# A change to a kernel

A Trainium2 kernel in raw Bass. Each change is traced through the code before it is run; then its result is given, and at the end why.

## The inputs

From the reference program:

~~~python
D_MODEL = 1024
BATCH = 1
SEQ = 512
DEPTH = 1
DEC_BATCH = 1
DEC_SEQ = 64
PAST_LEN = 128
CHUNK = 64
H_M = 4
HD_M = 128
D_M = H_M * HD_M
CONV_W = 4
H_FOX = 8
HD_FOX = 64
D_FOX = H_FOX * HD_FOX
FOX_BLOCK = 128
H_MEM = 4
HD_MEM = 128
D_MEM = H_MEM * HD_MEM
N_MEM = 256
N_BRANCH = 3
SPLIT_SIZES = (D_M, D_M, D_M, D_M, H_M, H_M, D_FOX, D_FOX, D_FOX, H_FOX, D_MEM, N_BRANCH * D_MODEL)
N_IN = 4 * D_M + 2 * H_M + 3 * D_FOX + H_FOX + D_MEM + N_BRANCH * D_MODEL
PEER_HEADS = 8
PEER_DQ = 256
N_KEYS = 128
N_EXPERTS = N_KEYS * N_KEYS
PEER_TOPK = 16
PEER_BLOCK = 256
EPS = 1e-6
kernel_name = 'hybrid_mlstm_fox_peer_stream'
~~~

The reference program's inputs, by name, type and shape:

~~~text
x_prompt: float32 [1, 512, 1024]
x_sample: float32 [1, 64, 1024]
mem_prompt: float32 [1, 256, 1024]
cache_fox_k: float32 [1, 1, 128, 8, 64]
cache_fox_v: float32 [1, 1, 128, 8, 64]
cache_fox_lf: float32 [1, 1, 128, 8]
state_mlstm_c: float32 [1, 1, 4, 128, 128]
state_mlstm_n: float32 [1, 1, 4, 128]
state_mlstm_m: float32 [1, 1, 4]
state_conv: float32 [1, 1, 3, 1024]
cache_mem_k: float32 [1, 1, 256, 4, 128]
cache_mem_v: float32 [1, 1, 256, 4, 128]
norm_mix: float32 [1, 1024]
w_in: float32 [1, 1024, 7184]
conv_w: float32 [1, 4, 1024]
conv_b: float32 [1, 1024]
b_m_i: float32 [1, 4]
b_m_f: float32 [1, 4]
norm_m_head: float32 [1, 512]
b_fox_f: float32 [1, 8]
norm_mem: float32 [1, 1024]
w_mem_kv: float32 [1, 1024, 1024]
w_up_m: float32 [1, 512, 1024]
w_up_f: float32 [1, 512, 1024]
w_up_c: float32 [1, 512, 1024]
w_out: float32 [1, 1024, 1024]
norm_ffn: float32 [1, 1024]
peer_wq: float32 [1, 1024, 2048]
peer_keys: float32 [1, 8, 2, 128, 128]
peer_u: float32 [1, 16384, 1024]
peer_v: float32 [1, 16384, 1024]
norm_final: float32 [1024]
~~~

## The kernel

This version passes the check below. Parts that the changes do not touch are left out, as marked.

~~~python
from contextlib import ExitStack
import concourse.bass as bass
from concourse import mybir
F32 = mybir.dt.float32
BF16 = mybir.dt.bfloat16
U32 = mybir.dt.uint32
ALU = mybir.AluOpType
ACT = mybir.ActivationFunctionType
AX = mybir.AxisListType
P = 128
D = 1024
KT = D // P
TP, TS = 512, 64
T = TP + TS
HALF = T // 2
NTT = 5
NMEM = 256
PAST = 128
HM, HF, HC = 4, 8, 4
FD = 64
NB = 3
EPS = 1e-6
NPH = 8
NKEY = 128
TOPK = 16
NHC = NPH * 2
NCH = 128
# ... lines 28 to 48 stand in the diff
NBLK = T // TBLK
GT = 4
BODY = RING
# ... lines 52 to 56 left out
N_MD, N_MA = 13, 13
def attention_items():
    items = [("fox", 2 * hp + hh, qi) for hp in range(HF // 2) for qi in range(NTT) for hh in range(2)]
    return items + [("mem", h, qi) for h in range(HC) for qi in range(NTT)]
def out_slot(kind, h):
    return h // 2 if kind == "fox" else 4 + h
def columns(kind, qi):
    if kind == "mem":
        return NMEM
    return (qi + 1) * P if qi < 4 else PAST + TS
def scale_of(kind):
    return FD ** -0.5 if kind == "fox" else 128 ** -0.5
# ... lines 69 to 74 stand in the diff
        BASE = (nc.sbuf_base + 63) // 64 * 64
        used = [BASE]
        def place(name, offset, shape, dt):
            return nc.alloc_sbuf_tensor_at(name, shape, dt, offset=offset)
# ... lines 79 to 86 left out
        def sem(name):
            return ctx.enter_context(nc.semaphore(name))
        ps = ctx.enter_context(nc.psum_tensor("ps", [P, 8, 512], F32))
        xT = sb("xT", [P, KT, T], F32)
        act_hi = sb("act_hi", [P, KT, T], BF16)
        act_lo = sb("act_lo", [P, KT, T], BF16)
        raw = sb("raw", [P, RAW, 1024], F32)
        w_hi = sb("w_hi", [P, RING, 1024], BF16)
        w_lo = sb("w_lo", [P, RING, 1024], BF16)
        par = sb("par", [P, N_PAR], F32)
        ones = sb("ones", [P, P], F32)
        ident = sb("ident", [P, P], F32)
# ... lines 99 to 102 left out
        epsb = sb("epsb", [P, 1], F32)
        oneb = sb("oneb", [P, 1], F32)
        ARENA = used[0]
        proj = place("proj", ARENA, [P, 24, T], F32)
        proj_b = place("proj_b", ARENA, [P, 24, 2, T], BF16)
# ... lines 108 to 114 left out
        mv = sb("mv", [P, NTT, 512], F32)
        fv = sb("fv", [P, NTT, 512], F32)
        qz = place("qz", V0, [P, 2, 2, T], F32)
        mg_hi = place("mg_hi", V0, [P, KT, T], BF16)
        mg_lo = place("mg_lo", V0 + KT * T * 2, [P, KT, T], BF16)
# ... lines 120 to 125 left out
        kpast = sb("kpast", [P, HF // 2, PAST], F32)
        vpast = sb("vpast", [P, 512], F32)
        W0 = used[0]
        wk = sb("wk", [P, 5, T], F32)
        R0 = used[0]
        lsig = sb("lsig", [40, T], F32)
        m_row = sb("m_row", [4, T], F32)
        nM = sb("nM", [4, T], F32)
# ... lines 134 to 139 stand in the diff
        sm = sb("sm", [P, 2, TS], F32)
        ws = sb("ws", [P, 8], F32)
        c0 = sb("c0", [P, HM, P], F32)
        n0 = sb("n0", [P, HM], F32)
        m0b = sb("m0b", [P, HM], F32)
        m0 = sb("m0", [4, 1], F32)
        xs = place("xs", W0 + 2 * T * 4, [P, KT, 3 + TS], F32)
        assert used[0] <= nc.sbuf_usable_end, used[0] - nc.sbuf_usable_end
        S = place("S", ARENA, [P, NTT, NHC, NKEY], F32)
# ... lines 149 to 180 left out
        Hb = sb("Hb", [P, 2, GRP, T], F32)
        wb = sb("wb", [P, 2, T], F32)
        fin_sq = sb("fin_sq", [P, KT, T], F32)
# ... lines 184 to 189 stand in the diff
        keys_in = sem("keys_in")
        consts, filled = sem("consts"), sem("filled")
        n_sq, n_ssq, n_rms, n_inv = sem("n_sq"), sem("n_ssq"), sem("n_rms"), sem("n_inv")
        n_scaled, n_hi, n_lo = sem("n_scaled"), sem("n_hi"), sem("n_lo")
        t_evac, nat_evac = sem("t_evac"), sem("nat_evac")
        row_dve, row_act, c_turned, cS_ready = sem("row_dve"), sem("row_act"), sem("c_turned"), sem("cS_ready")
        xs_ready, conv_step, conv_y, conv_done = sem("xs_ready"), sem("conv_step"), sem("conv_y"), sem("conv_done")
        early_out, late_out, conv_out = sem("early_out"), sem("late_out"), sem("conv_out")
        m_bc, m_s, m_arg, m_exp, m_mask = sem("m_bc"), sem("m_s"), sem("m_arg"), sem("m_exp"), sem("m_mask")
        m_sw, m_acc, m_act, m_dve, m_ssq = sem("m_sw"), sem("m_acc"), sem("m_act"), sem("m_dve"), sem("m_ssq")
        m_kt, m_st = sem("m_kt"), sem("m_st")
        q_apart, cum_zero = sem("q_apart"), sem("cum_zero")
# ... lines 202 to 209 stand in the diff
        b_col, b_hot, b_prod, b_evac, b_written = (
            sem("b_col"), sem("b_hot"), sem("b_prod"), sem("b_evac"), [sem("b_written0"), sem("b_written1")])
        h_written = [sem("h_written0"), sem("h_written1")]
        gh_in = [sem("gh_in0"), sem("gh_in1")]
        gelu_done, w_mul, w_hi_done, w_lo_done = sem("gelu_done"), sem("w_mul"), sem("w_hi_done"), sem("w_lo_done")
        v_ready, acc_done = sem("v_ready"), sem("acc_done")
        y_out = sem("y_out")
        items = attention_items()
# ... lines 218 to 297 left out
        def _(act):
# ... lines 299 to 324 left out
            def high_half(n, k, load_count=None):
                act.wait_ge(raw_loaded[k % RAW], load_count)
                act.activation(w_hi[:, k % RING, :], raw[:, k % RAW, :], ACT.Copy).then_inc(hi_ready, 1)
            def high_unit(n):
                if n >= RING:
                    act.wait_ge(unit_used, n - RING + 1)
                high_half(n, n, 16 * (n // RAW + 1))
# ... lines 332 to 342 left out
            root(1, wk[:, 1, :].rearrange("p (a b) -> p a b", a=2), ps[:, 0:2, 0:HALF])
            for n in range(RAW, RING):
                high_unit(n)
            high(1, mix_h, act_hi)
# ... lines 347 to 383 stand in the diff
            act.dma_start(o["m_p"], m_row[:, TP - 1:TP]).then_inc(late_out, 16)
# ... lines 385 to 390 stand in the diff
                    rows = P if j < 4 else TS
                    act.wait_ge(m_arg, q + 1)
                    buf = wk[0:rows, j % 2, 0:n]
                    act.activation(buf, buf, ACT.Exp).then_inc(m_exp, 1)
                    if j == 0:
                        act.wait_ge(m_bc, h + 1)
                        act.activation(sm[:, 0, :], ps[:, 3, 0:TS], ACT.Exp, bias=m0b[:, h:h + 1]).then_inc(m_act, 1)
                        act.activation(wk[:, 2, 0:TP], ps[:, 4, :], ACT.Exp, scale=-1.0).then_inc(m_act, 1)
                        act.activation(wk[:, 2, TP:T], ps[:, 3, TS:2 * TS], ACT.Exp, scale=-1.0).then_inc(m_act, 1)
                        act.wait_ge(m_dve, N_MD * h + 1)
# ... lines 401 to 422 stand in the diff
                act.wait_ge(a_tr, i + 1)
                if i >= 2:
                    act.wait_ge(a_pv, i - 1)
                dst = wk[:, 2 + i % 2, 0:512]
                if qi < 4:
                    act.activation(dst[:, 0:nb * P], ps[:, 2 + i % 2, 0:nb * P], ACT.Copy).then_inc(a_pt, 1)
                elif kind == "mem":
                    act.activation(dst.rearrange("p (b t) -> p b t", b=4)[:, 0:2, 0:TS],
                                   ps[:, 2 + i % 2, :].rearrange("p (b t) -> p b t", b=4)[:, 0:2, 0:TS],
                                   ACT.Copy).then_inc(a_pt, 1)
                else:
                    act.activation(dst[:, 0:TS], ps[:, 2 + i % 2, 0:TS], ACT.Copy)
                    act.activation(dst[0:TS, P:P + TS], ps[0:TS, 2 + i % 2, P:P + TS], ACT.Copy).then_inc(a_pt, 1)
            def out_high(i):
                kind, h, qi = items[i]
# ... lines 438 to 446 stand in the diff
                act.wait_ge(a_neg, i + 1)
                if i >= 2:
                    act.wait_ge(a_tr, i - 1)
                act.activation(wk[0:n, i % 2, 0:cols], ps[0:n, i % 2, 0:cols], ACT.Exp,
                               bias=st[0:n, i % 2, 0:1], scale=scale_of(kind),
# ... lines 452 to 491 stand in the diff
            act.dma_start(keys[:, :, :], a["keysT"]).then_inc(keys_in, 16)
            root(2, wk[:, 1, :].rearrange("p (a b) -> p a b", a=2), ps[:, 4:6, 0:HALF])
            high(2, proj[:, 8:8 + KT, :], act_hi)
            for q in range(NHC):
                n = U_WQ + q
                act.wait_ge(unit_used, n + 1)
# ... lines 498 to 573 left out
        def _(dve):
            def norm(i, x, col, rs, h, hi, lo):
# ... lines 576 to 578 left out
                for k in range(KT + 1):
                    if k < KT:
                        dve.scalar_tensor_tensor(out=h[:, k, :], in0=x[:, k, :], scalar=par[:, col + k:col + k + 1],
                                                 in1=rs, op0=ALU.mult, op1=ALU.mult).then_inc(n_scaled, 1)
                    if k and hi is not None:
                        dve.wait_ge(n_hi, KT * i + k)
                        dve.tensor_tensor(lo[:, k - 1, :], h[:, k - 1, :], hi[:, k - 1, :], ALU.subtract).then_inc(n_lo, 1)
            dve.wait_ge(par_in, 16)
            norm(0, mem_x, C_MEM, wk[:, 0, 0:NMEM], mem_h, mem_hi, mem_lo)
            norm(1, xT, C_MIX, wk[:, 1, :], mix_h, act_hi, act_lo)
# ... lines 589 to 599 stand in the diff
            dve.wait_ge(xs_ready, 1)
            step = 0
            for c in range(KT):
                y = wk[:, 3 + c % 2, :]
                w = [par[:, C_CW + 8 * j + c:C_CW + 8 * j + c + 1] for j in range(4)]
                if c >= 2:
                    dve.wait_ge(conv_done, c - 1)
                dve.tensor_scalar(y, proj[:, c, :], w[3], par[:, C_CB + c:C_CB + c + 1], ALU.mult,
                                  ALU.add).then_inc(conv_step, 1)
                step += 1
                for j in range(1, 4):
# ... lines 611 to 613 left out
                    last = dve.scalar_tensor_tensor(out=y[:, TP:T], in0=xs[:, c, 3 - j:3 - j + TS], scalar=w[3 - j],
# ... lines 615 to 623 left out
            two = lambda x: x.rearrange("p (a b) -> p a b", a=2)
# ... lines 625 to 651 left out
            for h in range(HM):
# ... lines 653 to 665 left out
                def weigh(j):
# ... lines 667 to 669 left out
                    buf = wk[0:rows, j % 2, :]
# ... lines 671 to 678 left out
                dve.wait_ge(m_act, N_MA * h + 1)
                dve.tensor_tensor(sm[:, 1, :], sm[:, 0, :], proj[:, MQ + h, TP:T], ALU.mult).then_inc(m_dve, 1)
# ... lines 681 to 683 left out
                        argument(j + 2)
                dve.wait_ge(m_act, N_MA * h + 8)
                dve.tensor_tensor(wk[:, 3, :], wk[:, 3, :], wk[:, 2, :], ALU.max).then_inc(m_dve, 1)
# ... lines 687 to 694 stand in the diff
                dve.scalar_tensor_tensor(out=wk[:, 4, :], in0=wk[:, 4, :], scalar=par[:, C_HEAD + h:C_HEAD + h + 1],
                                         in1=wk[:, 2, :], op0=ALU.mult, op1=ALU.mult).then_inc(m_dve, 1)
                dve.wait_ge(m_dve, md + 8)
                dve.wait_ge(m_act, N_MA * h + 12)
# ... lines 699 to 707 stand in the diff
                dve.tensor_tensor(proj_b[:, MO + h, 1, :], wk[:, 4, :], proj_b[:, MO + h, 0, :],
                                  ALU.subtract).then_inc(m_dve, 1)
                dve.wait_ge(m_st, h + 1)
                dve.tensor_copy(proj[:, MQ + h, 0:P + 1], ps[:, 2, 0:P + 1]).then_inc(m_dve, 1)
                dve.scalar_tensor_tensor(out=proj[:, MQ + h, 256:256 + P], in0=c0[:, h, :], scalar=ws[:, 5:6],
                                         in1=ps[:, 2, 256:256 + P], op0=ALU.mult, op1=ALU.add)
                dve.scalar_tensor_tensor(out=proj[:, MQ + h, 384:385], in0=n0[:, h:h + 1], scalar=ws[:, 5:6],
                                         in1=ps[:, 2, 384:385], op0=ALU.mult, op1=ALU.add).then_inc(m_dve, 1)
            def maxima(i):
                kind, h, qi = items[i]
                n, cols = P if qi < 4 else TS, columns(kind, qi)
# ... lines 719 to 721 left out
                dve.reduce_max(st[0:n, i % 2, 3:4], ps[0:n, i % 2, 0:cols], AX.X).then_inc(a_max, 1)
                dve.wait_ge(a_max, i + 1)
                dve.tensor_scalar(st[0:n, i % 2, 0:1], st[0:n, i % 2, 3:4], -scale_of(kind), None,
                                  ALU.mult).then_inc(a_neg, 1)
            def out_low(i):
                kind, h, qi = items[i]
# ... lines 728 to 737 stand in the diff
                    last = dve.tensor_copy(qz[rows, hp % 2, hh, :], proj[rows, FQ + hp, :])
                last.then_inc(q_apart, 1)
            dve.memset(qz[FD:P, :, 0, :], 0.0)
# ... lines 741 to 744 left out
            for i in range(len(items)):
                kind, h, qi = items[i]
                n, cols = P if qi < 4 else TS, columns(kind, qi)
# ... lines 748 to 754 left out
                dve.tensor_scalar(wk[0:n, i % 2, 0:cols], wk[0:n, i % 2, 0:cols], st[0:n, i % 2, 2:3], None,
                                  ALU.mult).then_inc(a_norm, 1)
                if i >= 2:
                    out_low(i - 2)
            out_low(len(items) - 2)
# ... lines 760 to 784 stand in the diff
                                  ALU.add).then_inc(x2_ready, 1)
            dve.wait_ge(x2_ready, KT)
            norm(2, xT, C_FFN, wk[:, 1, :], proj[:, 8:8 + KT, :], act_hi, act_lo)
# ... lines 788 to 917 left out
        def _(pe):
# ... lines 919 to 925 left out
            def tile(slot, rhs_hi, rhs_lo, bank, kts=KT, width=P, c0_=0, n=HALF, halves=2, ready=None):
                for k in range(kts):
                    if ready is not None:
                        pe.wait_ge(n_lo, ready + k + 1)
                    col = k * width + c0_
                    for w, x in ((w_hi, rhs_hi), (w_hi, rhs_lo), (w_lo, rhs_hi)):
                        for half in range(halves):
                            last = pe.matmul(ps[:, bank + half, 0:n], w[:, slot, col:col + P],
                                             x(k)[:, half * n:(half + 1) * n],
                                             start=(k == 0 and w is w_hi and x is rhs_hi),
                                             stop=(k == kts - 1 and w is w_lo))
                return last
            def natural(first, u, hi, lo, frames, banks):
                n = first + u
                pe.wait_ge(lo_ready, n + 1)
                for (f0, nf), bank in zip(frames, banks):
                    for k2 in range(2):
                        k = 2 * u + k2
                        for x, w in ((hi, w_hi), (lo, w_hi), (hi, w_lo)):
                            last = pe.matmul(ps[0:nf, bank, :], x[:, k, f0:f0 + nf],
# ... lines 946 to 948 left out
            a_hi, a_lo = (lambda k: act_hi[:, k, :]), (lambda k: act_lo[:, k, :])
            pe.wait_ge(consts, 8)
            sums(0, mem_sq, [ps[:, 4, 0:NMEM]], NMEM)
            sums(1, mix_sq, [ps[:, 0, 0:HALF], ps[:, 1, 0:HALF]], HALF)
            pe.wait_ge(n_rms, 2)
            for q in range(N_MEMK):
                pe.wait_ge(lo_ready, q + 1)
                if q >= 2:
                    pe.wait_ge(t_evac, q - 1)
                tile(q % RING, lambda k: mem_hi[:, k, :], lambda k: mem_lo[:, k, :], 2 * (q % 2), n=NMEM,
                     halves=1, ready=None if q else 0).then_inc(unit_used, 1)
# ... lines 960 to 982 stand in the diff
            last.then_inc(c_turned, 1)
            pe.wait_ge(row_dve, 16)
            pe.wait_ge(cS_ready, 2)
            pe.wait_ge(conv_done, KT)
            pe.wait_ge(small_in, 9 * 16)
            for h in range(HM):
                pick = ident[0:4, h:h + 1].broadcast_to((4, P))
                qT, kT = proj[:, MQ + h, :], proj[:, MK + h, :]
# ... lines 991 to 996 left out
                def scores(j):
# ... lines 998 to 1000 left out
                    if j < 4:
                        pe.matmul(ps[:, j % 2, 0:TP - P * j], kT[:, P * j:P * (j + 1)], qT[:, P * j:TP],
# ... lines 1003 to 1033 stand in the diff
                        pe.matmul(ps[:, 2, col:col + (P if col == 0 else 1)], wk[:, 0, P * j:P * (j + 1)], rhs(j),
                                  start=(j == 0), stop=(j == 3))
                pe.matmul(ps[:, 2, 256:256 + P], wk[0:TS, 1, 0:P], mv[0:TS, 4, P * h:P * (h + 1)], start=True, stop=True)
                pe.matmul(ps[:, 2, 384:385], wk[0:TS, 1, 0:P], ones[0:TS, 0:1], start=True, stop=True).then_inc(m_st, 1)
            def att_scores(i):
                kind, h, qi = items[i]
                n, cols = P if qi < 4 else TS, columns(kind, qi)
                out = ps[0:n, i % 2, 0:cols]
# ... lines 1042 to 1060 left out
            def att_values(i):
                kind, h, qi = items[i]
                n, cols = P if qi < 4 else TS, columns(kind, qi)
# ... lines 1064 to 1067 left out
                for b, (s0, ns) in enumerate(blocks):
                    last = pe.transpose(ps[0:ns, 2 + i % 2, b * P:b * P + n], wk[0:n, i % 2, s0:s0 + ns], ident[0:n, 0:n])
                last.then_inc(a_tr, 1)
            def att_out(i):
                kind, h, qi = items[i]
                n, cols = P if qi < 4 else TS, columns(kind, qi)
# ... lines 1074 to 1080 left out
                for b, (s0, ns) in enumerate(blocks):
                    if kind == "mem":
                        v = (mvN if qi < 4 else vc)[:, b, P * h:P * (h + 1)]
                    elif qi < 4:
                        v = fv[:, b, FD * h:FD * (h + 1)]
                    else:
                        v = vpast[:, FD * h:FD * (h + 1)] if b == 0 else fv[0:TS, 4, FD * h:FD * (h + 1)]
                    last = pe.matmul(ps[r0:r0 + rows, 4 + x % 2, 0:n], v, wk[0:ns, 2 + i % 2, b * P:b * P + n],
                                     start=(b == 0), stop=(b == len(blocks) - 1))
# ... lines 1090 to 1124 stand in the diff
                if j >= 2:
                    pe.wait_ge(x2_ready, j - 1)
                tile(n % RING, lambda k: mg_hi[:, k, :], lambda k: mg_lo[:, k, :], 2 * (j % 2)).then_inc(unit_used, 1)
            sums(2, proj[:, 0:KT, :], [ps[:, 4, 0:HALF], ps[:, 5, 0:HALF]], HALF)
            def key_scores(q):
# ... lines 1130 to 1132 left out
                for t in range(NTT):
                    n = P if t < 4 else TS
                    bank, col = (4 + 2 * (q % 2), t * P) if t < 4 else (5 + 2 * (q % 2), 0)
                    last = pe.matmul(ps[0:n, bank, col:col + NKEY], qr[:, q % 2, t * P:t * P + n], keys[:, q, :],
# ... lines 1137 to 1225 left out
def kernel(**x):
# ... lines 1227 to 1234 left out
    def tiles(w, width=P):
        k, c = w.shape
        return w.reshape(k // P, P, c // width, width).transpose(2, 1, 0, 3).reshape(c // width, P, -1)
    def pairs(w):
        return w.reshape(4, 2, P, 512).transpose(0, 2, 1, 3).reshape(4, P, 1024)
    w_in = x["w_in"][0]
    bounds = np.cumsum([0, 512, 512, 512, 512, HM, HM, 512, 512, 512, HF, 512, NB * D])
    mq, mk, mv, mo, mi, mf, fq, fk, fv, ff, cq, gates = [w_in[:, s:e] for s, e in zip(bounds[:-1], bounds[1:])]
    small = np.zeros((D, P), f32)
    small[:, 0:HM], small[:, 32:32 + HF], small[:, 64:64 + HM] = mf, ff, mi
# ... lines 1245 to 1258 stand in the diff
    for col, name in ((C_MIX, "norm_mix"), (C_FFN, "norm_ffn"), (C_FIN, "norm_final"), (C_MEM, "norm_mem")):
        par[:, col:col + KT] = channels(x[name].reshape(-1))
    par[:, C_HEAD:C_HEAD + HM] = channels(x["norm_m_head"][0])
    par[:, C_CW:C_CW + 32] = x["conv_w"][0].reshape(4, KT, P).transpose(2, 0, 1).reshape(P, 32)
    par[:, C_CB:C_CB + KT] = channels(x["conv_b"][0])
    par[0:HM, C_ZB], par[32:32 + HF, C_ZB], par[64:64 + HM, C_IB] = x["b_m_f"][0], x["b_fox_f"][0], x["b_m_i"][0]
# ... lines 1265 to 1292 left out
    y, fk = rows(r["y"]), rows(r["fk"])
# ... lines 1294 to 1307 left out
    return tuple(np.ascontiguousarray(v) for v in out)
~~~

## The check

Each version is built for the chip and then run in the instruction-level simulator with its race detector on. The run must end, and the outputs must be finite and agree with the reference within bounds. A version can fail by a data race, a semaphore race, a deadlock, NaN or inf, wrong values, a read of memory that it has not written, or a refusal by the build. The simulator fills memory that was never written with NaN and refuses most reads of bytes that still belong to an earlier tile. The race detector takes semaphore waits and drains, with what follows from them, as order. Queue order serves between TensorE's matmuls and transposes, except in the row-tile case below; on another engine it does not order a compute instruction's write after an earlier compute instruction's read, whatever the distance. It also counts as data races, when nothing orders them, two engines on one PSUM bank and 32-partition quadrant, reads included; two matmuls from different row tiles of one tiling mode into one bank and quadrant; and two Pool instructions in which different Q7 cores both read or both write the same 16 partitions, the cores being counted from each operand's start partition. A wait on an engine's compute instruction covers its earlier compute instructions. Most reads of SBUF or PSUM bytes last written under another tensor's name are refused, padding included.

## Change 1, to the kernel above

~~~diff
--- before.py
+++ after.py
@@ -28,21 +28,27 @@
 GRP = 4
 NG = NCH // GRP
 SQRT_HM = 128 ** -0.5
-N_MEMK, N_MEMV, N_T, N_MV, N_FV, N_SMALL = 4, 4, 24, 4, 4, 1
+N_MEMK, N_MEMV, N_T, N_SMALL, N_MV, N_FV = 4, 4, 8, 1, 4, 4
 U_MEMV = N_MEMK
 U_T = U_MEMV + N_MEMV
-U_MV = U_T + N_T
+U_SMALL = U_T + N_T
+U_MV = U_SMALL + N_SMALL
 U_FV = U_MV + N_MV
-U_SMALL = U_FV + N_FV
-U_MERGE = U_SMALL + N_SMALL
+U_FILL = U_FV + N_FV
 N_JP = 4
-N_PER_JP = NB + 2 * NB
-U_OUT = U_MERGE + N_JP * N_PER_JP
+N_PROJ, N_GATE = 16, N_JP * 2 * NB
+U_MERGE = U_FILL + N_PROJ + N_GATE
+U_OUT = U_MERGE + N_JP * NB
 U_WQ = U_OUT + KT
 U_PEER = U_WQ + NHC
 U_V = U_PEER + NCH
 RAW, RING = 4, 8
 MQ, MK, FQ, FK, CQ, MO = 0, 4, 8, 12, 16, 20
+FILL_SLOTS = [MO + k for k in range(4)] + [FQ + k for k in range(12)]
+PRE_TILES = 4
+PIECE = 8
+H_PIECES = (N_PROJ - PRE_TILES) * 6 // HM
+GATE_SLOTS = 8
 C_MIX, C_FFN, C_FIN, C_MEM, C_HEAD, C_CW, C_CB, C_ZB, C_IB = 0, 8, 16, 24, 32, 36, 68, 76, 77
 N_PAR = 78
 TBLK = 96
@@ -69,6 +75,15 @@
 def out_index(i):
     nf = HF * NTT
     return i // 2 if i < nf else nf // 2 + i - nf
+def gate_pieces(i):
+    n, total = (HF + HC) * NTT, 6 * N_GATE
+    return range(6 * N_PROJ + total * i // n, 6 * N_PROJ + total * (i + 1) // n)
+def gate_halves(i):
+    return [p // 3 for p in gate_pieces(i) if p % 3 == 2]
+def acc_slot(j):
+    return CQ + j % 4
+def merged_count(j):
+    return 4 * (j // 2) + 3 + j % 2
 def program(nc, a, o):
     ctx = ExitStack()
     with ctx:
@@ -134,6 +149,7 @@
         cum = sb("cum", [P, 704], F32)
         c_row = sb("c_row", [4, T], F32)
         cS = sb("cS", [P, NTT, HM], F32)
+        stage = place("stage", R0, [P, 2, T], F32)
         zrow = place("zrow", W0, [40, T], F32)
         trow = place("trow", W0 + 2304, [40, T], F32)
         st = sb("st", [P, 2, 4], F32)
@@ -184,6 +200,7 @@
         fin_y = sb("fin_y", [P, KT, T], F32)
         gd = nc.dram_tensor("gd", (NBLK, P, NCH, TBLK), F32, kind="Internal").ap()
         hd = nc.dram_tensor("hd", (NCH, P, T), F32, kind="Internal").ap()
+        gz = nc.dram_tensor("gz", (N_GATE, P, T), F32, kind="Internal").ap()
         raw_loaded = [sem(f"raw_loaded{i}") for i in range(RAW)]
         hi_ready, lo_ready, unit_used = sem("hi_ready"), sem("lo_ready"), sem("unit_used")
         mem_in, x_in, par_in, small_in, cw_in = sem("mem_in"), sem("x_in"), sem("par_in"), sem("small_in"), sem("cw_in")
@@ -202,8 +219,11 @@
         a_sc, a_max, a_neg, a_exp = sem("a_sc"), sem("a_max"), sem("a_neg"), sem("a_exp")
         a_rcp, a_norm, a_tr, a_pt = sem("a_rcp"), sem("a_norm"), sem("a_tr"), sem("a_pt")
         a_pv, a_oh, a_ol = sem("a_pv"), sem("a_oh"), sem("a_ol")
-        g_ready, g_evac, g_prod, g_acc, g_mhi, g_mlo = (
-            sem("g_ready"), sem("g_evac"), sem("g_prod"), sem("g_acc"), sem("g_mhi"), sem("g_mlo"))
+        g_ready, g_sig, g_prod, g_acc, g_mhi, g_mlo = (
+            sem("g_ready"), sem("g_sig"), sem("g_prod"), sem("g_acc"), sem("g_mhi"), sem("g_mlo"))
+        fill_half, fill_evac = sem("fill_half"), sem("fill_evac")
+        gate_out = [sem("gate_out0"), sem("gate_out1")]
+        gate_in = [sem(f"gate_in{i}") for i in range(GATE_SLOTS)]
         x2_ready = sem("x2_ready")
         q_evac, s_ready, s_evac = sem("q_evac"), sem("s_ready"), sem("s_evac")
         tk, tk_exp, tk_turned, soft, paired = sem("tk"), sem("tk_exp"), sem("tk_turned"), sem("soft"), sem("paired")
@@ -347,37 +367,58 @@
             for n in range(RING, RING + U_T):
                 high_unit(n)
             act.activation(mvN[:, :, :], ps[:, 4:6, :], ACT.Copy).then_inc(nat_evac, 1)
-            with act.Fori(0, N_T // RING) as i:
-                for k in range(RING):
-                    act.wait_ge(unit_used, i * RING + U_T + k + 1)
-                    high_half(None, U_T + k, i * 32 + 16 * ((U_T + RING + k) // RAW + 1))
+            for n in range(U_T, U_T + N_T):
+                high_unit(n + RING)
             act.wait_ge(t_evac, N_MEMK + N_T)
             act.dma_start(o["conv_p"], proj[:, 0:KT, TP - 3:TP]).then_inc(conv_out, 16)
             act.dma_start(o["conv_s"], proj[:, 0:KT, T - 3:T]).then_inc(conv_out, 16)
-            act.dma_start(o["fk"], proj[:, FK:FK + 4, :]).then_inc(early_out, 16)
             act.dma_start(o["memk"], mkT[:, :, :]).then_inc(early_out, 16)
             act.wait_ge(nat_evac, 1)
             act.dma_start(o["memv"], mvN[:, :, :]).then_inc(early_out, 16)
-            for first, buf in ((U_MV, mv), (U_FV, fv)):
+            high_unit(U_SMALL + RING)
+            def silu(c):
+                act.wait_ge(conv_y, c + 1)
+                act.activation(proj[:, c, :], wk[:, 3 + c % 2, :], ACT.Silu).then_inc(conv_done, 1)
+            for first, buf, convs in ((U_MV, mv, range(0, 4)), (U_FV, fv, range(4, 7))):
                 for n in range(first, first + 4):
                     high_unit(n + RING)
-                if buf is fv:
-                    act.wait_ge(conv_out, 2 * 16)
-                    for c in range(KT):
-                        act.wait_ge(conv_y, c + 1)
-                        act.activation(proj[:, c, :], wk[:, 3 + c % 2, :], ACT.Silu).then_inc(conv_done, 1)
+                act.wait_ge(conv_out, 2 * 16)
+                for c in convs:
+                    silu(c)
                 act.activation(buf[:, 0:4, :], ps[:, 4:8, :], ACT.Copy).then_inc(nat_evac, 1)
                 act.activation(buf[0:TS, 4, :], ps[0:TS, 2 if buf is mv else 3, :], ACT.Copy).then_inc(nat_evac, 1)
-            high_unit(U_SMALL + RING)
+            silu(7)
             act.wait_ge(nat_evac, 5)
             act.dma_start(o["fv_p"], fv[:, 0:4, :]).then_inc(early_out, 16)
             act.dma_start(o["fv_s"], fv[0:TS, 4, :]).then_inc(early_out, 16)
+            def fill_out(f):
+                t, half = f // 2, f % 2
+                if half:
+                    act.wait_ge(unit_used, U_FILL + t + 1)
+                else:
+                    act.wait_ge(fill_half, t + 1)
+                cols = slice(half * HALF, (half + 1) * HALF)
+                g = t - N_PROJ
+                if g < 0:
+                    dst = proj[:, FILL_SLOTS[t], cols]
+                else:
+                    dst = stage[:, g % 2, cols]
+                    if g >= 2 and not half:
+                        act.wait_ge(gate_out[g % 2], g // 2 * 16)
+                act.activation(dst, ps[:, 6 + half, 0:HALF], ACT.Copy).then_inc(fill_evac, 1)
+                if half:
+                    if g >= 0:
+                        act.wait_ge(fill_evac, f + 1)
+                        act.dma_start(gz[g], stage[:, g % 2, :]).then_inc(gate_out[g % 2], 16)
+                    high_unit(U_FILL + t + RING)
             act.wait_ge(row_dve, 2)
             act.activation(trow[:, :], zrow[:, :], ACT.Abs).then_inc(row_act, 1)
             act.wait_ge(row_act, 1)
             act.activation(trow[:, :], trow[:, :], ACT.Exp, scale=-1.0).then_inc(row_act, 1)
             act.wait_ge(row_act, 2)
             act.activation(trow[:, :], trow[:, :], ACT.Ln, bias=oneb[0:40, 0:1]).then_inc(row_act, 1)
+            for f in range(2 * PRE_TILES):
+                fill_out(f)
             act.wait_ge(row_dve, 16)
             act.dma_start(o["lf_p"], lsig[32:40, 0:TP]).then_inc(late_out, 16)
             act.dma_start(o["lf_s"], lsig[32:40, TP:T]).then_inc(late_out, 16)
@@ -385,6 +426,7 @@
             act.dma_start(o["m_s"], m_row[:, T - 1:T]).then_inc(late_out, 16)
             act.wait_ge(small_in, 9 * 16)
             for h in range(HM):
+                f0 = 2 * PRE_TILES + h * (H_PIECES // 3)
                 for j in range(5):
                     q = 5 * h + j
                     n = TP - P * j if j < 4 else TS
@@ -401,22 +443,28 @@
                         act.activation(ws[:, 0:4], cS[:, 0:4, h], ACT.Exp, bias=ws[:, 6:7]).then_inc(m_act, 1)
                         act.activation(ws[0:TS, 4:5], cS[0:TS, 4, h:h + 1], ACT.Exp, bias=ws[0:TS, 7:8]).then_inc(m_act, 1)
                         act.activation(ws[:, 5:6], m0b[:, h:h + 1], ACT.Exp, bias=ws[:, 7:8]).then_inc(m_act, 1)
+                        fill_out(f0)
+                    if j in (2, 3):
+                        fill_out(f0 + j - 1)
                 act.wait_ge(m_acc, 5 * h + 5)
-                act.activation(wk[:, 3, 0:TP], ps[:, 6, :], ACT.Abs).then_inc(m_act, 1)
-                act.activation(wk[:, 3, TP:T], ps[:, 7, TS:2 * TS], ACT.Abs).then_inc(m_act, 1)
+                act.activation(wk[:, 3, 0:TP], ps[:, 5, :], ACT.Abs).then_inc(m_act, 1)
+                act.activation(wk[:, 3, TP:T], ps[:, 3, 320:320 + TS], ACT.Abs).then_inc(m_act, 1)
+                fill_out(f0 + 3)
                 act.wait_ge(m_dve, N_MD * h + 6)
                 act.activation(wk[:, 2, :], wk[:, 4, :], ACT.Square).then_inc(m_act, 1)
+                fill_out(f0 + 4)
                 act.wait_ge(m_ssq, h + 1)
                 act.activation(wk[:, 2, 0:TP], ps[:, 0, :], ACT.Sqrt, bias=epsb[:, 0:1], scale=1.0 / P).then_inc(m_act, 1)
-                act.activation(wk[:, 2, TP:T], ps[:, 1, 0:TS], ACT.Sqrt, bias=epsb[:, 0:1], scale=1.0 / P).then_inc(m_act, 1)
+                act.activation(wk[:, 2, TP:T], ps[:, 3, 384:384 + TS], ACT.Sqrt, bias=epsb[:, 0:1], scale=1.0 / P).then_inc(m_act, 1)
                 act.activation(wk[:, 3, :], proj[:, MO + h, :], ACT.Sigmoid).then_inc(m_act, 1)
                 act.wait_ge(m_dve, N_MD * h + 9)
                 act.activation(proj_b[:, MO + h, 0, :], wk[:, 4, :], ACT.Copy).then_inc(m_act, 1)
+                fill_out(f0 + 5)
             act.wait_ge(m_dve, N_MD * HM)
             act.dma_start(o["cn_p"], proj[:, 0:HM, 0:P + 1]).then_inc(late_out, 16)
             act.dma_start(o["cn_s"], proj[:, 0:HM, 256:256 + P + 1]).then_inc(late_out, 16)
-            act.wait_ge(late_out, 6 * 16)
-            act.wait_ge(early_out, 5 * 16)
+            act.wait_ge(fill_evac, 2 * N_PROJ)
+            act.dma_start(o["fk"], proj[:, FK:FK + 4, :]).then_inc(early_out, 16)
             def copy_turned(i):
                 kind, h, qi = items[i]
                 nb = (qi + 1 if qi < 4 else 2) if kind == "fox" else 2
@@ -438,9 +486,13 @@
                 if kind == "fox" and h % 2 == 0:
                     return
                 slot, n = out_slot(kind, h), P if qi < 4 else TS
+                if i == 1:
+                    act.wait_ge(late_out, 6 * 16)
                 act.wait_ge(a_pv, i + 1)
                 act.activation(proj_b[:, slot, 0, qi * P:qi * P + n], ps[:, 4 + out_index(i) % 2, 0:n],
                                ACT.Copy).then_inc(a_oh, 1)
+            def load_gate(r):
+                act.dma_start(proj[:, FQ + r % GATE_SLOTS, :], gz[r]).then_inc(gate_in[r % GATE_SLOTS], 16)
             for i in range(len(items)):
                 kind, h, qi = items[i]
                 n, cols = P if qi < 4 else TS, columns(kind, qi)
@@ -452,40 +504,41 @@
                                accum_out=st[0:n, i % 2, 1:2]).then_inc(a_exp, 1)
                 if i >= 1:
                     copy_turned(i - 1)
+                    for f in gate_halves(i - 1):
+                        fill_out(f)
                 if i >= 2:
                     out_high(i - 2)
+                if i == HF * NTT + 6:
+                    act.wait_ge(early_out, 5 * 16)
+                    act.wait_ge(a_pv, HF * NTT)
+                    for b in range(2):
+                        act.wait_ge(gate_out[b], GATE_SLOTS // 2 * 16)
+                    for r in range(GATE_SLOTS):
+                        load_gate(r)
             copy_turned(len(items) - 1)
+            for f in gate_halves(len(items) - 1):
+                fill_out(f)
             out_high(len(items) - 2)
             out_high(len(items) - 1)
-            for jp in range(N_JP):
-                for u in range(N_PER_JP):
-                    n = U_MERGE + jp * N_PER_JP + u
-                    if u < NB:
-                        for j2 in range(2):
-                            r = jp * 12 + 2 * u + j2
-                            if j2:
-                                act.wait_ge(unit_used, n + 1)
-                            else:
-                                act.wait_ge(g_ready, jp * NB + u + 1)
-                            if jp:
-                                act.wait_ge(g_prod, 6 * (jp - 1) + 3 * j2 + u + 1)
-                            act.activation(proj[:, 8 + 2 * u + j2, :].rearrange("p (a b) -> p a b", a=2),
-                                           ps[:, 2 * (r % 2):2 * (r % 2) + 2, 0:HALF], ACT.Copy).then_inc(g_evac, 1)
-                    else:
-                        r = jp * 12 + 6 + (u - NB)
-                        m = jp * 6 + (u - NB)
-                        act.wait_ge(unit_used, n + 1)
-                        if m >= 2:
-                            act.wait_ge(g_prod, m - 1)
-                        act.activation(proj[:, 14 + m % 2, :].rearrange("p (a b) -> p a b", a=2),
-                                       ps[:, 2 * (r % 2):2 * (r % 2) + 2, 0:HALF], ACT.Sigmoid).then_inc(g_evac, 1)
-                    high_unit(n + RING)
-                    if u >= NB and (u - NB) % NB == 0 and jp * 2 + (u - NB) // NB > 0:
-                        j = jp * 2 + (u - NB) // NB - 1
-                        act.wait_ge(g_acc, 2 * (j + 1))
-                        act.activation(mg_hi[:, j, :], proj[:, 16 + j % 2, :], ACT.Copy).then_inc(g_mhi, 1)
-            act.wait_ge(g_acc, 2 * KT)
-            act.activation(mg_hi[:, KT - 1, :], proj[:, 16 + (KT - 1) % 2, :], ACT.Copy).then_inc(g_mhi, 1)
+            for b in range(2):
+                act.wait_ge(gate_out[b], N_GATE // 2 * 16)
+            def merged_high(j):
+                act.wait_ge(g_acc, merged_count(j))
+                act.activation(mg_hi[:, j, :], proj[:, acc_slot(j), :], ACT.Copy).then_inc(g_mhi, 1)
+            for r in range(N_GATE):
+                gate = proj[:, FQ + r % GATE_SLOTS, :]
+                act.wait_ge(gate_in[r % GATE_SLOTS], 16 * (r // GATE_SLOTS + 1))
+                act.activation(gate, gate, ACT.Sigmoid).then_inc(g_sig, 1)
+                if r >= 2 and r + GATE_SLOTS - 2 < N_GATE:
+                    act.wait_ge(g_prod, r - 1)
+                    load_gate(r + GATE_SLOTS - 2)
+                if r % 2:
+                    high_unit(U_MERGE + r // 2 + RING)
+                if r % 6 == 1 and r > 6:
+                    for j2 in range(2):
+                        merged_high((r // 6 - 1) * 2 + j2)
+            for j in range(KT - 2, KT):
+                merged_high(j)
             for n in range(U_OUT, U_WQ):
                 high_unit(n + RING)
             square(xT, proj[:, 0:KT, :], lambda k: (x2_ready, k + 1))
@@ -589,11 +642,10 @@
             for q in range(N_MEMK):
                 dve.wait_ge(unit_used, q + 1)
                 dve.tensor_copy(mkT[:, q, :], ps[:, 2 * (q % 2), 0:NMEM]).then_inc(t_evac, 1)
-            with dve.Fori(0, N_T // RING) as i:
-                for k in range(RING):
-                    dve.wait_ge(unit_used, i * RING + U_T + k + 1)
-                    dve.tensor_copy(proj[:, bass.ds(i * RING + k, 1), :].rearrange("p o (a b) -> p (o a) b", a=2),
-                                    ps[:, 2 * (k % 2):2 * (k % 2) + 2, 0:HALF]).then_inc(t_evac, 1)
+            for k in range(N_T):
+                dve.wait_ge(unit_used, U_T + k + 1)
+                dve.tensor_copy(proj[:, k, :].rearrange("p (a b) -> p a b", a=2),
+                                ps[:, 2 * (k % 2):2 * (k % 2) + 2, 0:HALF]).then_inc(t_evac, 1)
             dve.wait_ge(t_evac, N_MEMK + N_T)
             dve.wait_ge(cw_in, 16)
             dve.tensor_copy(xs[:, :, 3:3 + TS], proj[:, 0:KT, TP:T]).then_inc(xs_ready, 1)
@@ -687,8 +739,8 @@
                 dve.wait_ge(m_dve, md + 3)
                 dve.reciprocal(wk[:, 3, :], wk[:, 3, :]).then_inc(m_dve, 1)
                 dve.wait_ge(m_dve, md + 4)
-                dve.tensor_tensor(wk[:, 4, 0:TP], ps[:, 5, :], wk[:, 3, 0:TP], ALU.mult).then_inc(m_dve, 1)
-                dve.tensor_tensor(wk[:, 4, TP:T], ps[:, 7, 0:TS], wk[:, 3, TP:T], ALU.mult).then_inc(m_dve, 1)
+                dve.tensor_tensor(wk[:, 4, 0:TP], ps[:, 4, :], wk[:, 3, 0:TP], ALU.mult).then_inc(m_dve, 1)
+                dve.tensor_tensor(wk[:, 4, TP:T], ps[:, 3, 256:256 + TS], wk[:, 3, TP:T], ALU.mult).then_inc(m_dve, 1)
                 dve.wait_ge(m_act, N_MA * h + 11)
                 dve.reciprocal(wk[:, 2, :], wk[:, 2, :]).then_inc(m_dve, 1)
                 dve.wait_ge(m_dve, md + 7)
@@ -699,9 +751,9 @@
                 dve.tensor_tensor(wk[:, 4, :], wk[:, 4, :], wk[:, 3, :], ALU.mult).then_inc(m_dve, 1)
                 dve.wait_ge(m_kt, h + 1)
                 for j in range(4):
-                    dve.tensor_scalar(wk[:, 0, j * P:(j + 1) * P], ps[:, 4, j * P:(j + 1) * P], ws[:, j:j + 1], SQRT_HM,
+                    dve.tensor_scalar(wk[:, 0, j * P:(j + 1) * P], ps[:, 1, j * P:(j + 1) * P], ws[:, j:j + 1], SQRT_HM,
                                       ALU.mult, ALU.mult)
-                dve.tensor_scalar(wk[0:TS, 1, 0:P], ps[0:TS, 3, 128:256], ws[0:TS, 4:5], SQRT_HM, ALU.mult,
+                dve.tensor_scalar(wk[0:TS, 1, 0:P], ps[0:TS, 2, 0:P], ws[0:TS, 4:5], SQRT_HM, ALU.mult,
                                   ALU.mult).then_inc(m_dve, 1)
                 dve.wait_ge(m_act, N_MA * h + 13)
                 dve.wait_ge(m_dve, md + 9)
@@ -728,10 +780,12 @@
                 if kind == "fox" and h % 2 == 0:
                     return
                 slot, n, x = out_slot(kind, h), P if qi < 4 else TS, out_index(i)
+                if i == 1:
+                    dve.wait_ge(late_out, 6 * 16)
                 dve.wait_ge(a_oh, x + 1)
                 dve.tensor_tensor(proj_b[:, slot, 1, qi * P:qi * P + n], ps[:, 4 + x % 2, 0:n],
                                   proj_b[:, slot, 0, qi * P:qi * P + n], ALU.subtract).then_inc(a_ol, 1)
-            dve.wait_ge(late_out, 6 * 16)
+            dve.wait_ge(fill_evac, 2 * N_PROJ)
             def queries_apart(hp):
                 for hh in range(2):
                     rows = slice(FD * hh, FD * hh + FD)
@@ -760,25 +814,29 @@
             out_low(len(items) - 1)
             def merged_low(j):
                 dve.wait_ge(g_mhi, j + 1)
-                dve.tensor_tensor(mg_lo[:, j, :], proj[:, 16 + j % 2, :], mg_hi[:, j, :], ALU.subtract).then_inc(g_mlo, 1)
-            for j in range(KT):
-                jp, j2 = j // 2, j % 2
-                acc = proj[:, 16 + j % 2, :]
-                for b in range(NB):
-                    m = 3 * j + b
-                    if b == 0 and j >= 2:
-                        dve.wait_ge(g_mlo, j - 1)
+                dve.tensor_tensor(mg_lo[:, j, :], proj[:, acc_slot(j), :], mg_hi[:, j, :], ALU.subtract).then_inc(g_mlo, 1)
+            for r in range(N_GATE):
+                jp, b, j2 = r // 6, r % 6 // 2, r % 2
+                gate = proj[:, FQ + r % GATE_SLOTS, :]
+                acc = proj[:, acc_slot(2 * jp + j2), :]
+                if b == 0 and jp >= 2:
+                    dve.wait_ge(g_mlo, 2 * (jp - 2) + j2 + 1)
+                dve.wait_ge(g_sig, r + 1)
+                if j2:
+                    dve.wait_ge(unit_used, U_MERGE + r // 2 + 1)
+                else:
+                    dve.wait_ge(g_ready, r // 2 + 1)
+                dve.tensor_tensor(two((gate if b else acc)), ps[:, 2 * (r % 4):2 * (r % 4) + 2, 0:HALF], two(gate),
+                                  ALU.mult).then_inc(g_prod, 1)
+                if b:
+                    dve.wait_ge(g_prod, r + 1)
                     if b == 2:
-                        dve.wait_ge(g_acc, 2 * j + 1)
-                    dve.wait_ge(g_evac, jp * 12 + 6 + 3 * j2 + b + 1)
-                    dst = acc if b == 0 else proj[:, 17 + b, :]
-                    dve.tensor_tensor(dst, proj[:, 14 + m % 2, :], proj[:, 8 + 2 * b + j2, :], ALU.mult).then_inc(g_prod, 1)
-                    if b:
-                        dve.wait_ge(g_prod, m + 1)
-                        dve.tensor_tensor(acc, acc, dst, ALU.add).then_inc(g_acc, 1)
-                if j:
-                    merged_low(j - 1)
-            merged_low(KT - 1)
+                        dve.wait_ge(g_acc, 4 * jp + j2 + 1)
+                    dve.tensor_tensor(acc, acc, gate, ALU.add).then_inc(g_acc, 1)
+                if b == 1 and jp:
+                    merged_low(2 * (jp - 1) + j2)
+            for j in range(KT - 2, KT):
+                merged_low(j)
             for j in range(KT):
                 dve.wait_ge(unit_used, U_OUT + j + 1)
                 dve.tensor_tensor(two(xT[:, j, :]), ps[:, 2 * (j % 2):2 * (j % 2) + 2, 0:HALF], two(xT[:, j, :]),
@@ -960,23 +1018,38 @@
             for u in range(N_MEMV):
                 natural(U_MEMV, u, mem_hi, mem_lo, [(0, P), (P, P)], [4, 5])
             pe.wait_ge(n_lo, 2 * KT)
-            with pe.Fori(0, N_T // RING) as i:
-                for k in range(RING):
-                    pe.wait_ge(lo_ready, i * RING + U_T + k + 1)
-                    pe.wait_ge(t_evac, i * RING + N_MEMK + k - 1)
-                    tile((U_T + k) % RING, a_hi, a_lo, 2 * (k % 2)).then_inc(unit_used, 1)
+            for k in range(N_T):
+                pe.wait_ge(lo_ready, U_T + k + 1)
+                pe.wait_ge(t_evac, N_MEMK + k - 1)
+                tile((U_T + k) % RING, a_hi, a_lo, 2 * (k % 2)).then_inc(unit_used, 1)
+            pe.wait_ge(lo_ready, U_SMALL + 1)
+            pe.wait_ge(t_evac, N_MEMK + N_T)
+            tile(U_SMALL % RING, a_hi, a_lo, 0).then_inc(unit_used, 1)
             frames = [(t * P, P) for t in range(4)] + [(TP, TS)]
             pe.wait_ge(nat_evac, 1)
-            pe.wait_ge(t_evac, N_MEMK + N_T)
             for u in range(N_MV):
                 natural(U_MV, u, act_hi, act_lo, frames, [4, 5, 6, 7, 2])
             pe.wait_ge(nat_evac, 3)
             for u in range(N_FV):
                 natural(U_FV, u, act_hi, act_lo, frames, [4, 5, 6, 7, 3])
-            pe.wait_ge(lo_ready, U_SMALL + 1)
-            tile(U_SMALL % RING, a_hi, a_lo, 0).then_inc(unit_used, 1)
+            pe.wait_ge(nat_evac, 5)
+            def fill(p):
+                f, part = p // 3, p % 3
+                n, half = U_FILL + f // 2, f % 2
+                if part == 0:
+                    pe.wait_ge(lo_ready, n + 1)
+                    if f >= 2:
+                        pe.wait_ge(fill_evac, f - 1)
+                for m in range(part * PIECE, (part + 1) * PIECE):
+                    k = m // 3
+                    w, x = ((w_hi, act_hi), (w_hi, act_lo), (w_lo, act_hi))[m % 3]
+                    last = pe.matmul(ps[:, 6 + half, 0:HALF], w[:, n % RING, k * P:(k + 1) * P],
+                                     x[:, k, half * HALF:(half + 1) * HALF], start=(m == 0), stop=(m == 3 * KT - 1))
+                if part == 2:
+                    last.then_inc(unit_used if half else fill_half, 1)
+            for p in range(6 * PRE_TILES):
+                fill(p)
             pe.wait_ge(row_dve, 8)
-            pe.wait_ge(nat_evac, 5)
             for t in range(NTT):
                 n = P if t < 4 else TS
                 last = pe.transpose(ps[0:n, 2, 4 * t:4 * t + 4], c_row[:, t * P:t * P + n], ident[0:4, 0:4])
@@ -1003,31 +1076,40 @@
                                   start=True, stop=True).then_inc(m_s, 1)
                     else:
                         pe.matmul(ps[0:TS, 0, 0:TS], kT[:, TP:T], qT[:, TP:T], start=True, stop=True).then_inc(m_s, 1)
+                p0 = 6 * PRE_TILES + h * H_PIECES
                 scores(0)
                 scores(1)
+                for p in range(3):
+                    fill(p0 + p)
+                pe.wait_ge(m_act, N_MA * h + 3)
                 for j in range(5):
                     pe.wait_ge(m_sw, 5 * h + j + 1)
                     if j < 4:
                         sw = wk[:, j % 2, 0:TP - P * j]
-                        pe.matmul(ps[:, 5, P * j:TP], mv[:, j, P * h:P * (h + 1)], sw, start=(j == 0), stop=(j == 3))
-                        pe.matmul(ps[:, 6, P * j:TP], ones[:, :], sw, start=(j == 0), stop=(j == 3)).then_inc(m_acc, 1)
+                        pe.matmul(ps[:, 4, P * j:TP], mv[:, j, P * h:P * (h + 1)], sw, start=(j == 0), stop=(j == 3))
+                        pe.matmul(ps[:, 5, P * j:TP], ones[:, :], sw, start=(j == 0), stop=(j == 3)).then_inc(m_acc, 1)
                     else:
                         sw = wk[0:TS, 0, 0:TS]
                         pe.wait_ge(m_dve, N_MD * h + 2)
-                        pe.matmul(ps[:, 7, 0:TS], mv[0:TS, 4, P * h:P * (h + 1)], sw, start=True, stop=False)
-                        pe.matmul(ps[:, 7, 0:TS], c0[:, h, :], sm[:, 1, :], start=False, stop=True)
-                        pe.matmul(ps[:, 7, TS:2 * TS], ones[0:TS, :], sw, start=True, stop=False)
-                        pe.matmul(ps[:, 7, TS:2 * TS], n0[:, h:h + 1].broadcast_to((P, P)), sm[:, 1, :], start=False,
+                        pe.matmul(ps[:, 3, 256:256 + TS], mv[0:TS, 4, P * h:P * (h + 1)], sw, start=True, stop=False)
+                        pe.matmul(ps[:, 3, 256:256 + TS], c0[:, h, :], sm[:, 1, :], start=False, stop=True)
+                        pe.matmul(ps[:, 3, 320:320 + TS], ones[0:TS, :], sw, start=True, stop=False)
+                        pe.matmul(ps[:, 3, 320:320 + TS], n0[:, h:h + 1].broadcast_to((P, P)), sm[:, 1, :], start=False,
                                   stop=True).then_inc(m_acc, 1)
                     if j + 2 < 5:
                         scores(j + 2)
-                pe.wait_ge(m_act, N_MA * h + 3)
+                    for p in range(2):
+                        fill(p0 + 3 + 2 * j + p)
                 for j in range(4):
-                    pe.transpose(ps[:, 4, P * j:P * (j + 1)], kT[:, P * j:P * (j + 1)], ident[:, :])
-                pe.transpose(ps[0:TS, 3, 128:256], kT[:, TP:T], ident[:, :]).then_inc(m_kt, 1)
+                    pe.transpose(ps[:, 1, P * j:P * (j + 1)], kT[:, P * j:P * (j + 1)], ident[:, :])
+                pe.transpose(ps[0:TS, 2, 0:P], kT[:, TP:T], ident[:, :]).then_inc(m_kt, 1)
+                for p in range(13, 16):
+                    fill(p0 + p)
                 pe.wait_ge(m_act, N_MA * h + 9)
                 pe.matmul(ps[:, 0, :], ones[:, :], wk[:, 2, 0:TP], start=True, stop=True)
-                pe.matmul(ps[:, 1, 0:TS], ones[:, :], wk[:, 2, TP:T], start=True, stop=True).then_inc(m_ssq, 1)
+                pe.matmul(ps[:, 3, 384:384 + TS], ones[:, :], wk[:, 2, TP:T], start=True, stop=True).then_inc(m_ssq, 1)
+                for p in range(16, H_PIECES):
+                    fill(p0 + p)
                 pe.wait_ge(m_dve, N_MD * h + 10)
                 for col, rhs in ((0, lambda j: mv[:, j, P * h:P * (h + 1)]), (P, lambda j: ones[:, 0:1])):
                     for j in range(4):
@@ -1090,35 +1172,34 @@
                 last.then_inc(a_pv, 1)
             pe.wait_ge(m_dve, N_MD * HM)
             pe.wait_ge(m_act, N_MA * HM)
+            pe.wait_ge(fill_evac, 2 * N_PROJ)
             att_scores(0)
             for i in range(len(items)):
                 if i + 1 < len(items):
                     att_scores(i + 1)
+                pieces = list(gate_pieces(i))
+                fill(pieces[0])
                 att_values(i)
+                for p in pieces[1:]:
+                    fill(p)
                 if i >= 1:
                     att_out(i - 1)
             att_out(len(items) - 1)
             branch_slot = [MO, 0, 4]
             pe.wait_ge(a_ol, HF * NTT // 2 + HC * NTT)
-            for jp in range(N_JP):
-                for u in range(N_PER_JP):
-                    n = U_MERGE + jp * N_PER_JP + u
-                    pe.wait_ge(lo_ready, n + 1)
-                    if u < NB:
-                        s0 = branch_slot[u]
-                        for j2 in range(2):
-                            r = jp * 12 + 2 * u + j2
-                            if r >= 2:
-                                pe.wait_ge(g_evac, r - 1)
-                            last = tile(n % RING, lambda k: proj_b[:, s0 + k, 0, :], lambda k: proj_b[:, s0 + k, 1, :],
-                                        2 * (r % 2), kts=4, width=2 * P, c0_=j2 * P)
-                            last.then_inc(unit_used if j2 else g_ready, 1)
-                    else:
-                        r = jp * 12 + 6 + (u - NB)
-                        pe.wait_ge(g_evac, r - 1)
-                        tile(n % RING, a_hi, a_lo, 2 * (r % 2)).then_inc(unit_used, 1)
+            pe.wait_ge(fill_evac, 2 * (N_PROJ + N_GATE))
+            for u in range(N_JP * NB):
+                n, s0 = U_MERGE + u, branch_slot[u % NB]
+                pe.wait_ge(lo_ready, n + 1)
+                for j2 in range(2):
+                    r = 2 * u + j2
+                    if r >= 4:
+                        pe.wait_ge(g_prod, r - 3)
+                    last = tile(n % RING, lambda k: proj_b[:, s0 + k, 0, :], lambda k: proj_b[:, s0 + k, 1, :],
+                                2 * (r % 4), kts=4, width=2 * P, c0_=j2 * P)
+                    last.then_inc(unit_used if j2 else g_ready, 1)
             pe.wait_ge(g_mlo, KT)
-            pe.wait_ge(g_evac, 12 * N_JP)
+            pe.wait_ge(g_prod, N_GATE)
             for j in range(KT):
                 n = U_OUT + j
                 pe.wait_ge(lo_ready, n + 1)
@@ -1245,14 +1326,14 @@
     memkv = x["w_mem_kv"][0]
     gate_units = tiles(gates)
     up_units = [tiles(x[n][0], 2 * P) for n in ("w_up_m", "w_up_f", "w_up_c")]
-    merge = []
+    merge, gate_order = [], []
     for jp in range(N_JP):
         merge += [up_units[b][jp] for b in range(NB)]
-        merge += [gate_units[b * KT + 2 * jp + j2] for j2 in range(2) for b in range(NB)]
+        gate_order += [gate_units[b * KT + 2 * jp + j2] for b in range(NB) for j2 in range(2)]
     units = np.concatenate([
         tiles(memkv[:, :512]), pairs(memkv[:, 512:]),
-        tiles(np.concatenate([mq, mk, fq, fk, cq, mo], axis=1)), pairs(mv), pairs(fv), tiles(small),
-        np.stack(merge), tiles(x["w_out"][0]), tiles(x["peer_wq"][0]),
+        tiles(np.concatenate([mq, mk], axis=1)), tiles(small), pairs(mv), pairs(fv),
+        tiles(np.concatenate([mo, fq, fk, cq], axis=1)), np.stack(gate_order), np.stack(merge), tiles(x["w_out"][0]), tiles(x["peer_wq"][0]),
     ])
     assert units.shape == (U_PEER, P, 1024)
     par = np.zeros((P, N_PAR), f32)
~~~

### Trace

1. Hunks in order.
   - Constants: units become U_T=8..15, U_SMALL=16, U_MV=17, U_FV=21, U_FILL=25, U_MERGE=25+16+24=65, U_OUT=77, U_WQ=85. H_PIECES=12*6//4=18.
   - Helpers: `gate_pieces`, `gate_halves`, `acc_slot`, `merged_count`.
   - `stage` [P,2,T] F32 is placed at R0. DRAM `gz` holds 24 tiles.
   - Semaphores: g_sig, fill_half, fill_evac, gate_out[2], gate_in[8].
   - ACT: eight T tiles, small, mv and fv with `silu` split; `fill_out` on banks 6 and 7; the head loop's banks move to 5 and 3; the `late_out`/`early_out` waits move; gate halves run inside attention; the merge is rewritten.
   - DVE: T loop unrolled, head banks 4, 3, 1, 2; the `late_out` wait moves; the merge reads PSUM.
   - PE: T, small, natural, `fill`, head banks, attention fills, merge.
   - Host: units are reordered.

2. Do the unit counts agree? Old total before U_OUT: 4+4+24+4+4+1+36=77; new 77. Host order memkv, mq/mk (8), small, mv, fv, then mo, fq, fk, cq (16), gate_order (24), merge (12) matches the constants. FILL_SLOTS = 20..23, then 8..19, which is mo, fq, fk, cq. Closed.

3. Does the high-half stream stay in order? RING..15 come from the first loops, 16..23 from T, 24 from small, 25..32 from mv/fv, 33..72 from `high_unit(U_FILL + t + RING)`, t=0..39, 73..84 from the merge, 85..92 from the U_OUT loop. No gap or repeat.

4. Convolution split: silu(0..3) follows the mv units, 4..6 the fv units, 7 last. DVE at c waits `conv_done` c-1, so silu(4) needs conv_y 5, which needs conv_done 3, already given. `conv_out` 32 is awaited before silu writes proj. No cycle.

5. Can the head loop deadlock on fills? Head h has f0=8+6h. PE does pieces 0..2 before the j loop, two per j (3..12), 13..15 after the transposes, 16..17 after m_ssq. ACT takes f0 at j=0 (piece 2), f0+1 at j=2 (piece 5, PE j=1), f0+2 at j=3 (piece 8, PE j=2), f0+3 after m_acc (piece 11, PE j=4), f0+4 after Square (piece 14, before PE's wait on m_act 9), f0+5 last (piece 17, before PE's wait on m_dve 10). Piece 9 starts f0+3 and needs `fill_evac` f0+2, that is f0+1 evacuated, done by ACT at j=2. Piece 15 needs f0+3 evacuated, which ACT does before Square. No cycle.

6. Do the moved banks collide? Bank 4 was read by ACT as exp of ps[:,4,:] (m_act 3); PE now waits `m_act, N_MA*h+3` before writing bank 4. Bank 3 columns 256.. are written at j=4, after m_sw 5h+5. Columns 384.. are written after m_act 9, whose Square follows m_dve 6, hence both the Abs and the DVE reads of bank 3. In bank 3 each start=True group finishes before the next starts, so the cleared bits the Trainium skill describes under PSUM do no harm. Bank 1 receives the transposes after the last weigh of bank 1. The left-out lines of `argument` and of the bank broadcast cannot be checked. The printed lines close.

7. MO + h is read by ACT's Sigmoid after ACT wrote it in fill_out. PE's later fills wait `fill_evac`, and ACT then waits on fill_half/unit_used from those fills, so the write is ordered.

8. `stage` at R0: who else owns those bytes? `R0 = used[0]` precedes `lsig = sb("lsig", [40, T], F32)`, 576*4=2304 bytes per partition, and then m_row, another 2304 (a multiple of 64). So stage[:,0,:] lies on lsig and stage[:,1,:] on m_row. Among their late readers are ACT's DMAs: `o["lf_p"], lsig[32:40, 0:TP]`, lf_s, m_p and m_s, each incrementing `late_out`. Does ACT wait for these before its first stage write?

9. First stage write. total=144, n=60. gate_pieces(0)=range(96, 98): no p with p%3==2. gate_pieces(1)=range(96+2, 96+4)={98,99}; 98%3=2, so gate_halves(1)=[32]. f=32: t=16, half 0, g=0, destination stage[:,0,0:288]. With g=0 no `gate_out` wait applies. It is called in ACT iteration i=2, after copy_turned(1).

10. Where is the `late_out` wait? The old `act.wait_ge(late_out, 6 * 16)` before attention is removed. The new one stands in out_high under `if i == 1`. ACT iteration 2 runs `copy_turned(i - 1)`, then `fill_out(32)`, and then out_high(0), which returns at `if kind == "fox" and h % 2 == 0`. items[1] is h=1, so out_high(1) is called in iteration 3. The wait thus comes one iteration after the stage write.

11. Could another path carry the order? DVE's wait is likewise in out_low(1), called in its iteration 3, after its `late_out` wait before attention was removed. fill_out(32) waits fill_half 17, from PE piece 98. PE waits `fill_evac` 31, m_dve, m_act and lo_ready; none is incremented by the lf/m DMAs. ACT's `fill_evac` 32 wait covers ACT instructions only. The fk DMA is issued without a wait on late_out. Later ACT instructions in queue order do not order a DMA's completion: the Trainium skill's DMA page says the ordering available is the completion semaphore at its full increment. Lines 741-744 and 748-754 (DVE) and 1042-1060 (PE) are left out; the printed waits give no order.

12. Overlap: lf_p reads partitions 32..39, columns 0..511 of lsig; the ACT copy writes all 128 partitions, columns 0..287 of the same bytes. That is a DMA read against an ACT write with nothing between. The elapsed heads make wrong data unlikely, but the detector counts semaphores, not time. f=33 (piece 101) comes from gate_pieces(2)=range(100, 103), run in ACT iteration 3 before out_high(1), so it also precedes the wait and meets lf_p and lf_s. f=34 (piece 104) lies in gate_pieces(3)=range(103, 105), run in iteration 4, after the wait, so m_row is covered.

13. Remaining places. The cn_p/cn_s DMAs read proj slots 0..3; proj_b there is written first in out_high(1), after the wait. load_gate at i=46 waits early_out 80 (five DMAs with fk), a_pv 40 and both gate_out at 64, that is eight stored tiles. By then gate pieces up to 144*45//60=108 are evacuated, 18 tiles, so no stall.

14. Merge: r=0..23, bank pair 2*(r%4); PE waits g_prod r-3 for r>=4. load_gate(r+6) into slot (r-2)%8 waits g_prod r-1, product r-2. For b>0 the add reads the gate slot after product r-2, and g_prod r-1 does not cover that add: for r=4, load_gate(10) writes slot 2 while the add of r=2 reads it. ACT awaits g_prod 3 only, and the add follows that increment. A second unordered pair appears unless something else covers it, and ACT's g_acc waits begin only at r=7. It is met later than step 12.

15. Weighing: the earliest fault is in attention iteration 2, fill_out(32) writing stage over lsig with the lf_p store not awaited, present on every schedule. The merge's reload against the add is a second fault of the same kind. No deadlock or build refusal appeared. The forecast is a data race report.

Verdict before the run: it fails with a data race (chance of passing: 5 in 100).

### Result

The version failed with a data race.

~~~text
RaceCondition: Single-core race (core 0)
WRITE(stage_91) without proper synchronization with prior op READ(lsig_85) that updates late_out to 16, but this WRITE only waited on late_out >= 0. The prior op is SDMA packets on HWDGE queue of Activation (qActDynamicHW) engines 0,1,2,3,4,5,6,7 (#19 on engine 0).
Prior Instruction I-754 : ACT DMACopy wait:S[row_dve]>=16 out=[dt.float32@out_lf_p_set:[[512, 8], [1, 512]]] in=[dt.float32@lsig_85_set+18432:[[576, 8], [1, 512]]] queue=qActDynamicHW mode=Copy oob_is_err=True cce_op=AluOpType.bypass single_packet=False ant_dge_precooked=True  update:S[late_out]+=16
Current Instruction I-976 : ACT Activation wait:S[fill_half]>=17 out=[dt.float32@stage_91_set:[[1152, 128], [1, 288]]] in=[dt.float32@ps_set+3072:[[4096, 128], [1, 288]], 0, 1, 0] func=ActivationFunctionType.Copy  update:S[fill_evac]++1
~~~

## Trying a fix

Steps 8 to 12 found this: `stage_91` is written by `fill_out(32)`, the activation waiting for `fill_half` 17, over `lsig_85`, while the `lf_p` copy's `late_out` is unawaited. The wait belongs before the first stage write. Step 14's gate reload is mended too, with `g_acc`.

~~~diff
--- before.py
+++ after.py
@@ -404,4 +404,6 @@
                 else:
                     dst = stage[:, g % 2, cols]
+                    if g == 0 and not half:
+                        act.wait_ge(late_out, 6 * 16)
                     if g >= 2 and not half:
                         act.wait_ge(gate_out[g % 2], g // 2 * 16)
@@ -532,4 +534,6 @@
                 if r >= 2 and r + GATE_SLOTS - 2 < N_GATE:
                     act.wait_ge(g_prod, r - 1)
+                    if (r - 2) % 6 >= 2:
+                        act.wait_ge(g_acc, 4 * ((r - 2) // 6) + (r - 2) % 6 - 1)
                     load_gate(r + GATE_SLOTS - 2)
                 if r % 2:
~~~

All six `late_out` DMAs are issued before attention, so the new wait for 96 can end and orders every stage write after them. The add of gate `r - 2` brings `g_acc` to `4 * ((r - 2) // 6) + (r - 2) % 6 - 1`; it needs only signals given by then, so no cycle should form. The main risk is a hidden race resting on left-out lines, such as another reader of `lsig` or of a moved bank. Chance of passing: 77 in 100.

The patched version passed the check.

The run confirms that both mended places pass the check; the patched version was not run on a chip. The patch cures the overlap on `lsig` with a wait one attention iteration earlier than in `out_high`, whose own wait then adds nothing. For the gates that are added, the `g_acc` wait already covers the kept `g_prod` wait. No run tested the second hunk alone, so the need for it rests on the code.

## Why change 1 failed

The Trainium skill's DMA page gives the rule: only the full completion increment shows that a DMA has finished; that an ACT instruction comes later in the queue that issued the DMA does not show it. Before the change, `act.wait_ge(late_out, 6 * 16)` stood ahead of all attention work, and no `stage` lay at `R0`. The hazard exists on a chip too; four heads of work between issue and write make damage unlikely.

For the merge, the rule is that a slot may be reloaded only after its last reader. The old code wrote the product of a later branch to a slot of its own, `proj[:, 17 + b, :]`, so `g_prod` marked the last read of the gate slot. The change leaves the product in the gate slot, and the add then reads it there.

The trace in hindsight. The forecast of a data race was right. Steps 8 to 12 decided it, and the message settles step 11's doubt about left-out lines giving an order.

Step 14's second race is in the code. For r=4, `load_gate(10)` refills its slot after `g_prod` 3, while the add of r=2 signals `g_acc` 1. The failing run stopped before reaching it, so no message shows it. The patched version waits for `g_acc` 1 there.

Step 6 rested partly on left-out lines. Its "(m_act 3)" is off by one: the exp of `ps[:,4,:]` is the head's second `m_act` increment, and the third is the exp of bank 3. The wait for 3 covers both.

To carry over. When a change overlays a new buffer on bytes that an output DMA still reads and also moves the wait on that DMA, compute the loop trip of the buffer's first write and of the moved wait. When a slot is reloaded, wait for its last reader, here the add, rather than for the product before it.
